# A change to a kernel

A Trainium2 kernel in raw Bass. Each change is traced through the code before it is run; then its result is given, and at the end why.

## The inputs

From the reference program:

~~~python
D_MODEL = 1024
BATCH = 1
SEQ = 512
DEPTH = 2
GRID_W = 64
CTX_LEN = 256
MIX_WIDTH = D_MODEL
F_GROUPS = 4
F_CH = MIX_WIDTH // 2 // F_GROUPS
F_WIDTH = F_GROUPS * F_CH
H_DIFF = 4
DH = MIX_WIDTH // 2 // H_DIFF // 2
DV = 2 * DH
QK_WIDTH = H_DIFF * 2 * DH
ATT_WIDTH = H_DIFF * DV
F0 = 0
Q0 = F0 + F_WIDTH
K0 = Q0 + QK_WIDTH
V0 = K0 + QK_WIDTH
G0 = V0 + ATT_WIDTH
EVEN_IN = G0 + MIX_WIDTH
CONV_WIDTH = MIX_WIDTH
CONV_K = 3
ODD_IN = 4 * CONV_WIDTH
N_EVEN = (DEPTH + 1) // 2
N_ODD = DEPTH // 2
ROPE_BASE = 10000.0
Q_BLOCK = 128
EPS = 1e-6
ATTN_SCALE = DH ** -0.5
HEAD_DIM = 64
A_HEADS = 8
A_KV = 2
B_HEADS = 8
B_KV = 2
C_HEADS = 16
D_FF = 2816
WINDOW = 128
NA_KH = 8
NA_KW = 16
ROPE_THETA = 10000.0
EVEN_IN_2 = (A_HEADS + 2 * A_KV + B_HEADS + 2 * B_KV) * HEAD_DIM
EVEN_OUT = (A_HEADS + B_HEADS) * HEAD_DIM
ODD_IN_2 = 3 * C_HEADS * HEAD_DIM
ODD_OUT = C_HEADS * HEAD_DIM
NEG_INF = -1e30
_drawn_inputs = setup_inputs
def setup_inputs(seed=0):
    out = dict(first_inputs(seed))
    for name, value in second_inputs(seed + 1).items():
        if name != "x":
            out[name + "_2"] = value
    return out
def setup_inputs(seed=0):
    import zlib
    import numpy as np
    out = dict(_drawn_inputs(seed))
    spreads = {}
    factors = {'even_q_norm': 8.0,
     'even_k_norm': 8.0,
     'even_lambda_q1': 8.0,
     'even_subln': 6.927,
     'mix_norm_2': 2.692,
     'a_q_norm_2': 8.0,
     'a_k_norm_2': 8.0,
     'b_sink_2': 64.0,
     'c_rel_bias_2': 7.107}
    for name, (base, spread) in spreads.items():
        noise = np.random.default_rng([zlib.crc32(name.encode()), seed]).standard_normal(out[name].shape)
        drawn = base * np.exp(spread * noise) if base else spread * noise
        out[name] = __import__('jax').numpy.asarray(drawn.astype(out[name].dtype))
    for name, factor in factors.items():
        out[name] = (out[name] * factor).astype(out[name].dtype)
    return out
~~~

## The kernel

This version passes the check below. Parts that the changes do not touch are left out, as marked.

~~~python
import math
from contextlib import ExitStack
import concourse.bass as bass
from concourse import mybir
import numpy as np
P = 128
F32 = mybir.dt.float32
F32R = mybir.dt.float32r
ALU = mybir.AluOpType
ACT = mybir.ActivationFunctionType
AX = mybir.AxisListType
D = 1024
TOK = 512
CTX = 256
KEYS = TOK + CTX
DH = 64
# ... lines 17 to 51 left out
CALLS = []
# ... lines 53 to 64 left out
def calls_before(c, what):
    return sum(1 for x in CALLS[:c] if (x[2] is not None if what == "norm" else x[4]))
# ... lines 67 to 69 left out
def build(nc, wstream, vecs, lams, xt, ctxt, cmat, rope, dft, wmask, nmask, nbias, out):
    with ExitStack() as ctx:
        def sb(name, shape, dt=F32):
            return ctx.enter_context(nc.sbuf_tensor(name, shape, dt))
        def sem(name):
            return ctx.enter_context(nc.semaphore(name))
# ... lines 76 to 78 left out
        ar = sb("ar", [P, 30720], F32R)
# ... lines 80 to 89 left out
        pb = ctx.enter_context(nc.psum_tensor("pb", [P, 8, 512], F32))
        ident, ones, bones, by_pairs, by_partners = (mat[:, i, :] for i in range(5))
# ... lines 92 to 94 left out
        def area(off, a, b):
            return ar[:, off:off + a * b].rearrange("p (a b) -> p a b", a=a)
# ... lines 97 to 115 left out
        E_VP = [[ar[:, o:o + 8 * P].rearrange("p (s k c) -> p s k c", s=2, k=4)
                 for o in (8192 + 6144 * g + 5120, 20480 + 1024 * g)] for g in range(2)]
        E_PT = [[area(4096 * b + 2048 * s, 4, TOK) for s in range(2)] for b in range(2)]
        Y2 = [area(22528 + 4096 * s, KT, TOK) for s in range(2)]
        O_V = ar[:, 8192:17408].rearrange("p (z k q c) -> p z k q c", z=18, k=4, q=2)
        O_Y = [[ar[:, 8192 + 1024 * hp + TOK * s:8192 + 1024 * hp + TOK * (s + 1)] for hp in range(KT)] for s in range(2)]
# ... lines 122 to 148 left out
        def half_side(w):
            return [s for s in (w - 6, w - 5, w - 4)
                    if 0 <= s < 32 and s + 2 + late(s) + (s > 0 and s % 4 == 0) == w]
# ... lines 152 to 156 left out
        def weights(part, n, t=0):
            if isinstance(t, int) and t == 0 and n in OWN_HOME:
                return ar[:, OWN_HOME[n] + GW * part:OWN_HOME[n] + GW * (part + 1)]
            return W[part][:, n % SPLIT, :]
        OWN_HOME.update({SPL0["odd2_out"] + 2 + i: 17408 + 2 * GW * i for i in range(4)})
        OUT_BANKS = (0, 1, 4, 5, 0, 1, 2, 3)
        OWN_HOME.update({SPL0["even_out"] + 2 + i: 14336 + 2 * GW * i for i in range(5)})
# ... lines 164 to 169 stand in the diff
            c = 64 + GAINS.index(name) + (4 if partner else 0)
            return tiny[:, c:c + 1]
        def axial(ap):
            return ap.rearrange("p (h c x) -> p h x c", c=2, x=32)
        def rotated(c):
            return pb[:, ROT_BANKS[calls_before(c, "rope") % 2], :]
# ... lines 176 to 194 left out
        s_fab_hi, s_fab_lo = sem("fourier_ab_hi"), sem("fourier_ab_lo")
        s_fo = sem("fourier_out")
# ... lines 197 to 202 stand in the diff
        s_xr, s_even, s_odd = sem("x_times_root"), sem("n0_even_tiles"), sem("n0_odd_tiles")
        s_vhi, s_vlo, s_vt = sem("v_hi"), sem("v_lo"), sem("v_turned")
# ... lines 205 to 213 left out
        at = {n: sem("attn_" + n) for n in ("s", "mx", "e", "r", "p0", "p", "t", "hi", "lo", "o", "ob", "osq", "oss",
                                            "oln", "ors", "y", "yhi", "ylo", "dg", "oad", "c")}
        bt = {n: sem("attn2_" + n) for n in ("s", "mx", "e", "sink", "r", "p", "t", "hi", "lo", "o", "yhi", "ylo")}
        ct = {n: sem("attn3_" + n) for n in ("s", "mx", "e", "p", "t", "hi", "lo", "o", "yhi", "y0", "ylo", "qk_hi", "bm", "r")}
        ht = {n: sem("conv_" + n) for n in ("s", "yhi", "ylo")}
# ... lines 219 to 232 left out
        LATER = {"n2": ("ffn1_g", 0), "n3": ("mix_g", 0), "n4": ("ffn2_g", 0), "n5": ("ffn1_g", 8), "n6x": ("mix_g", 8), "n7": ("ffn2_g", 8)}
        LAST_SQUARE = ("n1", "n8")
        def norm0(norm, what):
# ... lines 236 to 245 left out
            return sum(of(k) for k in NORMS[:NORMS.index(norm)])
# ... lines 247 to 292 left out
        def _(pool):
            pool.memset(still[:, :], 0.0).then_inc(s_still, 1)
            pool.wait_ge(s_still, 1)
            def split(g, n, t=0, guard=True, pairs=False, after=None):
# ... lines 297 to 302 left out
                if guard:
                    pool.wait_ge(s_group, t * RAW + (n - SPLIT + 1) if after is None else after)
# ... lines 305 to 307 left out
                pool.tensor_tensor(lo, src, hi.bitcast(F32), ALU.subtract).then_inc(s_split, 1)
# ... lines 309 to 325 left out
            def sinks(w):
                if w >= 16 + 4:
                    pool.wait_ge(bt["e"], 2 * (w - 4) + 2)
                else:
                    pool.wait_ge(bt["t"], 2 * (w - 4) + 2)
                for side in range(2):
                    h = 4 * side + (w % 16) // 4
                    pool.tensor_tensor(tb[:, P_ROWS[w % 4][side], SINK:SINK + 1], vcol("sink", h), still[:, 1:2],
                                       ALU.add).then_inc(bt["sink"], 1)
            def bias_mask(w):
# ... lines 336 to 342 left out
                for side in range(2):
                    b0 = 3 * P * side + first
                    pool.tensor_tensor(O_P[2 * (w % 5) + side][:, 0:n], masks[:, at_mask:at_mask + n],
                                       bias_buffer(hp)[:, b0:b0 + n], ALU.subtract).then_inc(ct["bm"], 1)
            for seg, groups in SEGMENTS:
# ... lines 348 to 380 left out
                if seg == "even2_out":
                    split(g0, n0)
                    for w in range(32):
# ... lines 384 to 388 left out
                        pool.wait_ge(bt["r"], w + 1)
                        for side in range(2):
                            p = tb[:, P_ROWS[w % 4][side], (0 if w < 16 else SINK - n):(n if w < 16 else SINK)]
                            pool.tensor_scalar(p, p, tiny[:, 40 + 2 * (w % 4) + side:41 + 2 * (w % 4) + side], 1.0,
                                               ALU.mult, ALU.mult).then_inc(bt["p"], 1)
# ... lines 394 to 427 left out
        def _(pe):
# ... lines 429 to 473 left out
            def sum_squares_late(norm, bank=7):
# ... lines 475 to 477 left out
                pe.matmul(pb[:, bank, :], ones, sq[(KT - 1) % 2], start=False, stop=True).then_inc(ns["ss"], 1)
            def sum_squares(norm, bank=7, n=TOK):
                pe.wait_ge(ns["acc"], norm0(norm, "acc") + KT)
                pe.matmul(pb[:, bank, 0:n], ones, acc[:, 0:n], start=True, stop=True).then_inc(ns["ss"], 1)
            def h_ready(norm, part="lo"):
                return lambda k: pe.wait_ge(ns[part], norm0(norm, part) + k + 1)
# ... lines 484 to 512 left out
            def fold_rows(src, bank):
                for q in range(4):
                    mm = pe.matmul(pb[:, bank, 8 * q:8 * q + 8], src[:, q * P:(q + 1) * P], fold, start=True, stop=True)
# ... lines 516 to 538 left out
            def fourier2(g):
# ... lines 540 to 542 left out
                elif g == 0:
                    pe.wait_ge(ns["rs"], norm0("n0c", "rs") + 1)
                for t in range(4):
                    for part in range(2):
                        for i, (a, b) in enumerate(PASSES):
                            mm = pe.matmul(pb[:, 6 + g % 2, HALF * (t // 2):HALF * (t // 2) + HALF],
                                           FAB[g % 2][a][:, t, part * P:(part + 1) * P],
                                           DFTN[part][b][:, t, :], start=(t % 2 == 0 and part == 0 and i == 0),
                                           stop=(t % 2 == 1 and part == 1 and i == 2))
# ... lines 552 to 558 left out
                if 2 <= m < 6:
                    fourier2(m - 2)
            def qk_extra(c):
# ... lines 562 to 568 stand in the diff
            for m in range(4):
                n = SPL0["k"] + m
                bank_free(TILE0["k"] + m)
# ... lines 572 to 597 left out
            for i in range(4):
                n = SPL0["v"] + i
                arrived(n)
                for kk in range(2):
                    k = 2 * i + kk
                    for t in (3, 4, 0, 1, 2, 5) if k == KT - 1 else range(6):
                        if k == 0 and t == 3:
                            pe.wait_ge(s_qm, 11)
                        if k == 0 and t == 5:
                            pe.wait_ge(s_ev, TILE0["v"])
                        for q, (a, b) in enumerate(PASSES):
                            mm = pe.matmul(pb[:, VA_BANKS[t], :], HA[a][:, k, t * P:(t + 1) * P],
                                           W[b][:, n % SPLIT, kk * TOK:(kk + 1) * TOK],
                                           start=(k == 0 and q == 0), stop=(k == KT - 1 and q == 2))
# ... lines 612 to 616 left out
            def scores_a(u):
# ... lines 618 to 621 left out
                for i, (a, b) in enumerate(PASSES):
                    for n0, n1, bank in ((0, TOK, 4), (TOK, KEYS, 5)):
                        for m in range(2):
                            rows = slice(64 * m, 64 * m + 64)
                            mm = pe.matmul(pb[:, bank + 2 * m, 0:n1 - n0], QA[a][rows, h, t * P:(t + 1) * P],
# ... lines 627 to 629 left out
            def turn_a(u):
                pe.wait_ge(at["p"], u + 1)
                for half in range(2):
                    if u >= 1:
                        pe.wait_ge(at["lo"], 2 * (u - 1) + half + 1)
                    elif half == 0:
# ... lines 636 to 640 left out
            def values_a(p, part):
                h, t0 = p // 2, 2 * (p % 2) * P
                if part == 0:
# ... lines 644 to 646 left out
                for k in range(3 * part, 3 * part + 3):
# ... lines 648 to 650 left out
                if part == 1:
# ... lines 652 to 656 left out
            def even_out_part(m, k0, k1):
# ... lines 658 to 661 left out
                for k in range(k0, k1):
                    pe.wait_ge(at["ylo"], k + 1)
# ... lines 664 to 671 left out
            for u in range(21):
                if u < 16:
                    scores_a(u)
                if 2 <= u < 18:
                    if u - 1 in SUMS_AT:
                        pe.wait_ge(at["oln"], SUMS_AT.index(u - 1) + 1)
# ... lines 678 to 692 left out
                if u in SUMS_AT:
                    if u == 20:
                        even_out_part(1, 0, 3)
                    out_sums_a(SUMS_AT.index(u))
# ... lines 697 to 715 left out
            for m in range(8):
                bank_free(TILE0["odd_out"] + m)
                group(m % 4, SPL0["odd_out"] + m, lambda b, k: YO[b][:, k, :],
                      (lambda k: pe.wait_ge(ht["ylo"], k + 1)) if m == 0 else None)
# ... lines 720 to 738 left out
            ffn("ffn0")
            def even2_tile(m):
# ... lines 741 to 746 stand in the diff
                group(m % 4, SPL0["even2"] + m, lambda b, k: H[b][:, k, :], h_ready("n3") if m == 0 else None,
                      middle=extras)
# ... lines 749 to 759 left out
            def scores_b(w):
                g, i, j = pair_b(w)
                if 2 <= w < 18:
                    pe.wait_ge(bt["e"], 2 * (w - 2) + 2)
                elif w >= 18:
                    pe.wait_ge(bt["mx"], w - 1)
                lo, hi = (0, 4) if g == 0 else (chunks_of(j)[0], chunks_of(j)[-1] + 1)
                for q, (a, b) in enumerate(PASSES):
                    for side in range(2):
# ... lines 769 to 772 left out
                        if q == 2:
                            mm.then_inc(bt["s"], 1)
            def turn_b(w):
                g, i, j = pair_b(w)
                for side in range(2):
                    n = 2 * w + side
                    pe.wait_ge(bt["p"], n + 1)
                    if n >= 3:
                        pe.wait_ge(bt["lo"], n - 2)
# ... lines 782 to 786 left out
                    mm.then_inc(bt["t"], 1)
            GLOBAL = [[(k, 2 * half, 2 * half + 2) for k in range(4)] for half in range(2)]
            BANDED = [[(1, 0, 2), (0, 0, 2), (2, 1, 2)], [(2, 2, 4), (3, 2, 4), (1, 2, 3)]]
            def values_b(half, side):
                head = half // 2
                g = head // 4
                pe.wait_ge(bt["lo"], 4 * half + 2 + side + 1)
                if side == 0 and half % 2 == 0 and head >= 1:
                    pe.wait_ge(bt["ylo"], head)
# ... lines 796 to 802 left out
                if side == 1:
                    mm.then_inc(bt["o"], 1)
            pe.wait_ge(s_ev, TILE0["even2"] + 10)
            pe.wait_ge(s_qlo, 17)
            def out_piece(m, k0, k1):
                arrived(SPL0["even2_out"] + m)
                for k in range(k0, k1):
                    pe.wait_ge(bt["ylo"], k + 1)
                    for i, (a, b) in enumerate(PASSES):
                        mm = pe.matmul(pb[:, m, :], weights(a, SPL0["even2_out"] + m)[:, k * P:(k + 1) * P],
                                       Y2[b][:, k, :], start=(k == 0 and i == 0), stop=(k == KT - 1 and i == 2))
                if k1 == KT:
                    mm.then_inc(s_group, 1)
            for w in range(32 + 5):
# ... lines 817 to 836 left out
                if w == 34:
                    pe.wait_ge(bt["mx"], 31)
# ... lines 839 to 897 left out
            def values_c(half, side):
                hp, which = divmod(half, 2)
                pe.wait_ge(ct["lo"], 4 * half + 2 + side + 1)
                if side == 0 and half >= 1:
                    pe.wait_ge(ct["ylo"], 2 * half)
# ... lines 903 to 923 left out
            def out_c(m, k):
# ... lines 925 to 931 left out
                pe.wait_ge(ct["ylo"], 4 * k + 4)
# ... lines 933 to 963 left out
        def _(act):
# ... lines 965 to 967 left out
            def norm_square(norm, k, src, n=TOK):
                if k >= 2:
                    act.wait_ge(ns["acc"], norm0(norm, "acc") + k - 1)
                act.activation(sq[k % 2][:, 0:n], src, ACT.Square).then_inc(ns["sq"], 1)
# ... lines 972 to 979 left out
            def norm_hi(norm, k, dst, t_in, shift=None):
                act.wait_ge(ns["t"], norm0(norm, "t") + k + 1)
                if shift is None:
                    act.activation(dst, t_in, ACT.Copy).then_inc(ns["hi"], 1)
# ... lines 984 to 1003 left out
            act.activation(tb[:, 2, :], pb[:, 0, :], ACT.Copy).then_inc(s_row, 1)
# ... lines 1005 to 1029 left out
            for m in range(3, 8):
                gate_silu(m)
                if m == 3:
                    act.wait_ge(s_ld["dftc"], 16)
                    act.activation(DFTC[0], nb[:, 0, 0:256], ACT.Copy).then_inc(s_dft_hi, 1)
                if m in (4, 5):
                    act.wait_ge(s_ld["dft"], 16)
                    act.activation(flat(DFTN[m - 4][0]), flat(tb[:, 2 * (m - 4):2 * (m - 4) + 2, :]), ACT.Copy)\
                        .then_inc(s_dft_hi, 1)
            act.preload_act_table_set(LN_EXP)
            for m in range(6):
                if m < 4:
# ... lines 1042 to 1044 left out
                    act.activation(FU[m % 2][0], pb[:, m % 4, :], ACT.Copy).then_inc(s_fu_hi, 1)
                if 1 <= m < 5:
                    g = m - 1
                    for half in range(2):
                        act.wait_ge(s_f1, 2 * g + half + 1)
                        if g >= 2:
                            act.wait_ge(s_f2, g - 1)
                        act.activation(FAB[g % 2][0][:, 2 * half:2 * half + 2, :].rearrange("p a b -> p (a b)"),
# ... lines 1053 to 1058 stand in the diff
                for i in range(4):
                    to, of = 32 * i, 32 * (i ^ 1)
                    ins = act.activation(out[to:to + 32, :], pb[of:of + 32, bank, :], ACT.Copy,
                                         scale=1.0 if i % 2 else -1.0)
                ins.then_inc(s_qrot, 1)
            def qk_root(c):
                n = CALLS[c][5]
# ... lines 1066 to 1068 left out
                else:
                    act.wait_ge(s_qss, calls_before(c, "norm") + 1)
                    act.activation(sd[:, 0:n], pb[:, 6 if n == TOK else 5, 0:n], ACT.Ln, scale=1.0 / DH, bias=eps_col)\
                        .then_inc(s_qrs, 1)
                act.wait_ge(s_qrs, 2 * calls_before(c, "norm") + 1)
                act.activation(nb[:, 4, 0:n], sd[:, 0:n], ACT.Exp, scale=-0.5).then_inc(s_qrs, 1)
            def qk_hi_part(c, dst):
                act.wait_ge(s_qm, c + 1)
# ... lines 1077 to 1082 stand in the diff
                qk_square(2 * m, m % 4)
                qk_square(2 * m + 1, (m + 2) % 4)
                qk_rotate(2 * m, m % 4)
# ... lines 1086 to 1097 left out
            for n, t in enumerate((3, 4, 0, 1, 2, 5)):
# ... lines 1099 to 1102 left out
                act.activation(VA[0][:, t, :], pb[:, VA_BANKS[t], :], ACT.Copy).then_inc(s_vhi, 1)
            def turned_hi(v, half):
                act.wait_ge(at["t"], 2 * v + half + 1)
                act.activation(PTA[v // 2 % 2][0][:, 3 * half:3 * half + 3, (v % 2) * P:(v % 2) * P + P],
                               pb[:, 2 + half, 0:3 * P].rearrange("p (a b) -> p a b", a=3),
                               ACT.Copy).then_inc(at["hi"], 1)
            for u in range(23):
                if u == 16:
                    act.wait_ge(s_ada, COUNT["ada0"] + COUNT["ada1"])
                    act.activation(tb[:, 7, :], pb[:, 0, :], ACT.Copy).then_inc(s_row, 1)
                if u >= 8 and u % 4 == 0 and u < 21:
                    h = (u - 8) // 4
                    act.wait_ge(at["o"], 2 * h + 2)
                    act.activation(nb[:, 1, :], pb[:, 1, :], ACT.Square).then_inc(at["osq"], 1)
                if u - 1 in SUMS_AT:
                    h = SUMS_AT.index(u - 1)
# ... lines 1119 to 1122 left out
                if u - 2 in SUMS_AT:
                    h = SUMS_AT.index(u - 2)
                    act.wait_ge(at["y"], h + 1)
                    act.activation(YA[0][:, 4 + h, :], nb[:, 4, :], ACT.Copy).then_inc(at["yhi"], 1)
# ... lines 1127 to 1145 left out
                if 1 <= u < 5:
                    act.activation(YA[0][:, u - 1, :], x[:, u - 1, :], ACT.Copy).then_inc(at["yhi"], 1)
            act.wait_ge(at["ylo"], 8)
            act.dma_start(x[:, :, :], xt).then_inc(s_ld["x2"], 16)
            def next_norm(norm, m, evacuated):
                act.wait_ge(s_ev, evacuated)
                if norm == "n6":
                    act.activation(col_order(H[0][:, m, :]), by_column(x[:, m, :]), ACT.Copy,
                                   scale=vcol("mix_g", 8 + m)).then_inc(ns["hi"], 1)
                if norm in LATER:
                    gain, i = LATER[norm]
                    scale = vec[:, VEC[gain] + i + m:VEC[gain] + i + m + 1] if isinstance(m, int) else \
                        vec[:, bass.ds(m + (VEC[gain] + i), 1)]
                    act.activation(tile(H[0], m), xtile(m), ACT.Copy, scale=scale).then_inc(ns["hi"], 1)
            def tail(norm, tile0):
# ... lines 1161 to 1165 left out
                elif norm != "n3":
                    norm_rstd(norm)
            def hi_tiles(norm, shift=None, permute=False):
                for k in range(KT):
# ... lines 1170 to 1175 left out
                    if shift is None:
                        act.activation(dst, src, ACT.Copy).then_inc(ns["hi"], 1)
# ... lines 1178 to 1182 left out
            with act.Fori(0, 8) as t:
# ... lines 1184 to 1186 left out
                act.activation(tile(YO[0], t), tb[:, 6, :], ACT.Copy).then_inc(ht["yhi"], 1)
            act.preload_act_table_set(LN_EXP)
            tail("n2", TILE0["odd_out"])
            def ffn(name):
                t0, i, nxt = TILE0[name], FFN_NUM[name], FFN_NEXT[name]
                with act.Fori(0, JT // 2) as t:
                    for j in range(2):
# ... lines 1194 to 1196 left out
                        act.activation(tile(A_FFN[0], t * 2 + j), tb[:, 6 + j, :], ACT.Copy)\
# ... lines 1198 to 1201 left out
            dest = {0: E_Q[0][0][:, 0, :], 1: E_Q[0][0][:, 1, :], 2: E_Q[0][0][:, 2, :], 3: E_Q[0][0][:, 3, :],
                    4: E_K[0][0], 5: E_K[1][0], 6: E_Q[1][0][:, 0, :], 7: E_Q[1][0][:, 1, :],
                    8: E_Q[1][0][:, 2, :], 9: E_Q[1][0][:, 3, :]}
# ... lines 1205 to 1210 stand in the diff
                if m > 0:
                    qk_hi_part(c - 1, dest[m - 1])
                if CALLS[c][2] is not None:
                    qk_root(c)
                if m == 0:
                    act.wait_ge(s_eps, 1)
                    act.wait_ge(s_qrs, 2 * calls_before(c, "norm") + 2)
# ... lines 1218 to 1222 left out
            def v_hi(i):
                act.wait_ge(s_vt, i + 1)
                act.wait_ge(s_zero, 2 * (i + 1))
                for side in range(2):
                    cols = slice(64 * side, 64 * side + 64)
                    act.activation(E_VP[i][0][:, side, :, cols],
# ... lines 1229 to 1234 stand in the diff
                    if v % 2 == 0 and v >= 4:
                        act.wait_ge(bt["o"], v // 2 - 1)
                    for side in range(2):
                        n = 2 * v + side
                        act.wait_ge(bt["t"], n + 1)
# ... lines 1240 to 1250 stand in the diff
                    act.wait_ge(bt["mx"], w + 1)
                    if w == 3:
                        act.wait_ge(s_vt, 2)
                    if g == 1:
                        act.wait_ge(bt["sink"], 2 * (w - 16) + 2)
                    elif w >= 4:
                        act.wait_ge(bt["t"], 2 * (w - 4) + 2)
                    for side in range(2):
                        p, col = tb[:, P_ROWS[w % 4][side], (0 if g == 0 else SINK - n):(n if g == 0 else SINK + 1)], \
                            2 * (w % 4) + side
                        act.activation(p, pb[:, S_BANKS[w % 2][side], 0:n] if g == 0 else p, ACT.Exp,
                                       bias=tiny[:, 8 + col:9 + col], accum_out=tiny[:, 16 + col:17 + col])\
                            .then_inc(bt["e"], 1)
# ... lines 1264 to 1270 left out
            def v_rows_hi(half):
                act.wait_ge(s_group, SPL0["odd2_v"] + 4 * half + 4)
                for t in range(4):
                    act.activation(O_V[:, 8 * half + 2:8 * half + 10, t, 0, :],
                                   pb[:, 4 * half + t, :].rearrange("p (z c) -> p z c", z=8), ACT.Copy,
# ... lines 1276 to 1286 left out
            def qk_hi(m):
# ... lines 1288 to 1291 left out
                act.activation(O_QK[i % 2][w][0], pb[:, m % 2, :], ACT.Copy, scale=-SCALE if w == 0 else 1.0)\
# ... lines 1293 to 1297 left out
            for w in range(32 + 5):
                if w % 2 == 1 and (w + 3) // 2 < 16:
                    qk_hi((w + 3) // 2)
                if w >= 6 and w % 2 == 0:
# ... lines 1302 to 1304 left out
                    for side in range(2):
                        rows = slice(64 * side, 64 * side + 64)
                        act.activation(O_Y[0][hp][rows, 2 * P * which:2 * P * (which + 1)],
                                       pb[0:64, 7, 2 * P * side:2 * P * (side + 1)], ACT.Copy).then_inc(ct["yhi"], 1)
                if 1 <= w < 33:
                    v = w - 1
                    act.wait_ge(ct["r"], v + 1)
                    for side in range(2):
                        p, col = O_P[2 * (v % 5) + side][:, 0:P * len(chunks_of(v % 4))], 40 + 2 * (v % 4) + side
                        act.activation(p, p, ACT.Copy, scale=tiny[:, col:col + 1]).then_inc(ct["p"], 1)
                if 2 <= w < 34:
# ... lines 1316 to 1320 left out
                    for side in range(2):
                        n = 2 * v + side
                        act.wait_ge(ct["t"], n + 1)
                        act.activation(O_PT[side][0][:, c0:c0 + cs, j * P:(j + 1) * P],
                                       pb[:, CT_BANKS[n % 3], 0:cs * P].rearrange("p (a b) -> p a b", a=cs),
                                       ACT.Copy).then_inc(ct["hi"], 1)
# ... lines 1327 to 1342 left out
        def _(dve):
# ... lines 1344 to 1386 left out
            def norm_lo(norm, k, dst_lo, dst_hi, t_buf, shift=None):
                dve.wait_ge(ns["hi"], norm0(norm, "hi") + k + 1)
                if shift is None:
                    dve.wait_ge(ns["t"], norm0(norm, "t") + k + 1)
                    dve.tensor_tensor(dst_lo, t_buf, dst_hi, ALU.subtract).then_inc(ns["lo"], 1)
# ... lines 1392 to 1401 left out
            def n0_lo(k):
                dve.wait_ge(s_odd if k % 2 else s_even, k // 2 + 1)
                dve.wait_ge(ns["hi"], k + 1)
                dve.tensor_tensor(HA[1][:, k, 0:TOK], pb[:, 2 + k % 2, :], HA[0][:, k, 0:TOK].bitcast(F32),
                                  ALU.subtract).then_inc(ns["lo"], 1)
# ... lines 1407 to 1432 left out
            dve.tensor_tensor(DFTC[1], nb[:, 0, 0:256], DFTC[0].bitcast(F32), ALU.subtract).then_inc(s_dft_lo, 1)
            for i in range(2):
                dve.wait_ge(s_dft_hi, 2 + i)
                dve.tensor_tensor(flat(DFTN[i][1]), flat(tb[:, 2 * i:2 * i + 2, :]), flat(DFTN[i][0]).bitcast(F32),
                                  ALU.subtract)\
                    .then_inc(s_dft_lo, 1)
            for m in range(6):
                if m < 4:
# ... lines 1441 to 1443 left out
                    dve.tensor_tensor(FU[m % 2][1], pb[:, m % 4, :], FU[m % 2][0].bitcast(F32), ALU.subtract)\
                        .then_inc(s_ev, 1)
                if 1 <= m < 5:
                    g = m - 1
                    for half in range(2):
# ... lines 1449 to 1451 left out
                        dve.tensor_tensor(dst[1], pb[:, 4 + half, :], dst[0].bitcast(F32), ALU.subtract)\
                            .then_inc(s_fab_lo, 1)
                if m >= 2:
# ... lines 1455 to 1459 left out
                    link(dve.tensor_tensor(tb[:, 4, HALF:TOK], even, tb[:, 5, 0:HALF], ALU.subtract))
                    dve.tensor_tensor(x[:, g, :], tb[:, 4, :], x[:, g, :], ALU.mult).then_inc(s_fo, 1)
            def qk_gain(c, bank):
                _, _, gain, scale, roped, n = CALLS[c]
                if gain is not None:
                    scale = gain_of(gain)
                if c >= 2:
                    dve.wait_ge(s_qm, c if roped else c - 1)
                if not roped:
                    dve.wait_ge(s_qsq, calls_before(c, "norm") + 1)
                    dve.tensor_scalar(tb[:, 5, 0:n], pb[:, bank, 0:n], scale, None, ALU.mult).then_inc(s_qcx, 1)
                    return
                dve.wait_ge(s_qrot, calls_before(c, "rope") + 1)
                if c == 0:
# ... lines 1474 to 1479 stand in the diff
                    dve.tensor_scalar(tb[:, 5, :], pb[:, 5, :], EPS / D, EPS * EPS, ALU.mult, ALU.add)\
                        .then_inc(s_eps, 1)
                    dve.wait_ge(s_eps, 1)
                else:
                    dve.wait_ge(s_qrs, 2 * calls_before(c, "norm"))
                    dve.wait_ge(ns["rs"], norm0("n3", "rs") + 1)
                dve.wait_ge(s_qss, calls_before(c, "norm") + 1)
                dve.scalar_tensor_tensor(sd, pb[:, 6, :], 1.0 / DH, tb[:, 5, :], ALU.mult, ALU.add).then_inc(s_qms, 1)
            def qk_done(c, evacuated):
                _, _, gain, scale, roped, n = CALLS[c]
                if c >= 12 and gain is not None:
# ... lines 1491 to 1493 left out
                if roped:
                    table = 0 if gain is not None else 2
                    by = gain_of(gain, partner=True) if gain is not None else scale
                    link(dve.scalar_tensor_tensor(rotated(c), rotated(c), by, rt[:, table + 1, :], ALU.mult, ALU.mult))
                    if gain is not None:
# ... lines 1499 to 1502 left out
                if gain is not None:
                    dve.wait_ge(s_qrs, 2 * calls_before(c, "norm") + 2)
# ... lines 1505 to 1508 left out
            def qk_lo_part(c, hi, lo):
                dve.wait_ge(s_qhi, c + 1)
                dve.tensor_tensor(lo, tb[:, 4, 0:CALLS[c][5]], hi.bitcast(F32), ALU.subtract).then_inc(s_qlo, 1)
            for m in range(4):
# ... lines 1513 to 1515 left out
                    qk_lo_part(2 * m - 1, KA[0][:, m - 1, TOK:KEYS], KA[1][:, m - 1, TOK:KEYS])
                qk_done(2 * m, TILE0["k"] + m + 1)
# ... lines 1518 to 1523 stand in the diff
                else:
                    qk_lo_part(7 + m, QA[0][:, m - 1, :], QA[1][:, m - 1, :])
                qk_done(8 + m, TILE0["q"] + m + 1)
            qk_lo_part(11, QA[0][:, 3, :], QA[1][:, 3, :])
            def v_part_lo(n):
                t = (3, 4, 0, 1, 2, 5)[n]
                bank = VA_BANKS[t]
                dve.wait_ge(s_vhi, n + 1)
                dve.tensor_tensor(VA[1][:, t, :], pb[:, bank, :], VA[0][:, t, :].bitcast(F32), ALU.subtract)\
                    .then_inc(s_ev if bank < 4 else s_vlo, 1)
            def gated(h):
                dve.wait_ge(at["osq"], h + 1)
                dve.wait_ge(at["ylo"], 4 + h)
# ... lines 1537 to 1543 left out
            def turned_lo(v, half):
                cols = slice((v % 2) * P, (v % 2) * P + P)
                dst = [PTA[v // 2 % 2][part][:, 3 * half:3 * half + 3, cols] for part in range(2)]
                dve.wait_ge(at["hi"], 2 * v + half + 1)
                dve.tensor_tensor(dst[1], pb[:, 2 + half, 0:3 * P].rearrange("p (a b) -> p a b", a=3),
                                  dst[0].bitcast(F32), ALU.subtract).then_inc(at["lo"], 1)
            for n in range(3):
                v_part_lo(n)
            for u in range(23):
                head = (u - 8) // 4 if u >= 8 and u % 4 == 0 and u < 21 else None
                if head is not None and head < 3:
                    gated(head)
# ... lines 1556 to 1563 left out
                if u == 0:
# ... lines 1565 to 1573 left out
                    link(dve.tensor_tensor(tiny[:, 6:7], tiny[:, 5:6], tiny[:, 4:5], ALU.subtract))
                    dve.tensor_scalar(tiny[:, 6:7], tiny[:, 6:7], -LAM_INIT, None, ALU.add).then_inc(s_lam, 1)
                if head == 3:
                    eps_added(head)
                    gated(head)
                if 2 <= u < 18:
                    turned_lo(u - 2, 0)
                if u - 1 in SUMS_AT:
                    h = SUMS_AT.index(u - 1)
# ... lines 1583 to 1586 left out
                if u - 2 in SUMS_AT:
                    h = SUMS_AT.index(u - 2)
                    dve.wait_ge(at["yhi"], 4 + h + 1)
                    dve.tensor_tensor(YA[1][:, 4 + h, :], nb[:, 4, :], YA[0][:, 4 + h, :].bitcast(F32),
                                      ALU.subtract).then_inc(at["ylo"], 1)
# ... lines 1592 to 1598 left out
                if 2 <= u < 6:
                    dve.wait_ge(at["yhi"], u - 1)
                    dve.tensor_tensor(YA[1][:, u - 2, :], x[:, u - 2, :], YA[0][:, u - 2, :].bitcast(F32),
                                      ALU.subtract).then_inc(at["ylo"], 1)
# ... lines 1603 to 1616 left out
            def tail(norm, seg, groups_per_tile, group0, tile0, scale, permute=False, bank0=0, banks=None):
                for m in range(8):
# ... lines 1619 to 1628 left out
                    if norm in LATER:
                        gain, i = LATER[norm]
# ... lines 1631 to 1640 left out
            def norm_tiles(norm, scale, shift=None, permute=False):
                dve.wait_ge(ns["rs"], norm0(norm, "rs") + 1)
                root, t_buf = (pb[:, 4, :], pb[:, 5:7, :]) if norm == "n1" else (rstd, tb[:, 0:2, :])
                for k in range(KT + 1):
                    if k < KT:
                        norm_now(norm, k, x[:, k, :], root, scale(k), t_buf[:, k % 2, :])
                    if k >= 1:
# ... lines 1648 to 1654 left out
                        norm_lo(norm, q, lo, hi, t_in, None if shift is None else shift(q))
# ... lines 1656 to 1662 left out
            with dve.Fori(0, 8) as t:
# ... lines 1664 to 1685 left out
                dve.wait_ge(ht["yhi"], t + 1)
                dve.tensor_tensor(tile(YO[1], t), tb[:, 6, :], tile(YO[0], t).bitcast(F32), ALU.subtract)\
                    .then_inc(ht["ylo"], 1)
            chain[0] += 8 * LINKS
            tail("n2", "odd_out", 1, SPL0["odd_out"], TILE0["odd_out"], lambda m: par[:, 72 + m:73 + m])
            def ffn(name):
                n0, t0, i = SPL0[name], TILE0[name], FFN_NUM[name]
                dve.wait_ge(ns["rs"], norm0(FFN_X[name], "rs") + 1)
                with dve.Fori(0, JT // 2) as t:
                    for j in range(2):
# ... lines 1696 to 1704 left out
                        dve.tensor_tensor(tile(A_FFN[1], t * 2 + j), tb[:, 6 + j, :],
                                          tile(A_FFN[0], t * 2 + j).bitcast(F32), ALU.subtract)\
# ... lines 1707 to 1716 left out
            for m in range(11):
                dve.wait_ge(s_group, SPL0["even2"] + m + 1)
                if m == 5:
                    dve.wait_ge(s_table, 2)
                if m == 10:
# ... lines 1722 to 1727 stand in the diff
                    qk_done(c, TILE0["even2"] + m + 1)
                    c += 1
# ... lines 1730 to 1732 left out
            def v_lo(i):
                dve.wait_ge(s_vhi, 6 + 2 * i + 2)
                for side in range(2):
                    cols = slice(64 * side, 64 * side + 64)
                    dve.tensor_tensor(E_VP[i][1][:, side, :, cols],
                                      pb[:, V_BANKS[i], :].rearrange("p (k c) -> p k c", k=4)[:, :, cols],
                                      E_VP[i][0][:, side, :, cols].bitcast(F32), ALU.subtract).then_inc(s_vlo, 1)
# ... lines 1740 to 1742 left out
            def reciprocals(v):
                c = 2 * (v % 4)
                dve.wait_ge(bt["e"], 2 * v + 2)
                dve.reciprocal(tiny[:, 40 + c:42 + c], tiny[:, 16 + c:18 + c]).then_inc(bt["r"], 1)
            for w in range(32 + 6):
                if 1 <= w < 17 and w != 2:
                    reciprocals(w - 1)
                if w < 32:
                    g, i, j, c = w // 16, (w % 16) // 4, w % 4, 2 * (w % 4)
                    dve.wait_ge(bt["s"], 2 * w + 2)
                    s0, s1 = S_BANKS[w % 2]
                    if g == 0:
                        dve.tensor_reduce(tiny[:, 8 + c:10 + c], pb[:, s0:s1 + 1, :], AX.X, ALU.max, negate=True)\
                            .then_inc(bt["mx"], 1)
                    else:
# ... lines 1758 to 1761 left out
                        dve.wait_ge(bt["t"], 2 * (w - 4) + 2)
# ... lines 1763 to 1768 left out
                        dve.scalar_tensor_tensor(tiny[:, 8 + c:10 + c], tiny[:, b:b + 2], -1.0, minus_sink[:, :, i],
                                                 ALU.mult, ALU.min).then_inc(bt["mx"], 1)
                if 17 <= w < 33:
                    reciprocals(w - 1)
                if w == 1:
                    v_lo(0)
                    reciprocals(1)
# ... lines 1776 to 1781 stand in the diff
                    for side in range(2):
                        n = 2 * v + side
                        dst = [E_PT[side][part][:, c0:c0 + cs, j * P:(j + 1) * P] for part in range(2)]
# ... lines 1785 to 1796 stand in the diff
            def v_rows_lo(half):
                for t in range(4):
                    dve.wait_ge(s_vhi, 10 + 4 * half + t + 1)
                    dst = [O_V[:, 8 * half + 2:8 * half + 10, t, s, :] for s in range(2)]
                    dve.scalar_tensor_tensor(dst[1], pb[:, 4 * half + t, :].rearrange("p (z c) -> p z c", z=8),
                                             rcol[:, t:t + 1], dst[0].bitcast(F32), ALU.mult, ALU.subtract)\
# ... lines 1803 to 1805 left out
            def qk_lo(m):
                i, w = divmod(m, 2)
                dve.wait_ge(ct["qk_hi"], m + 1)
                dve.scalar_tensor_tensor(O_QK[i % 2][w][1], pb[:, m % 2, :], -SCALE if w == 0 else 1.0,
                                         O_QK[i % 2][w][0].bitcast(F32), ALU.mult, ALU.subtract)\
# ... lines 1811 to 1813 left out
            for w in range(32 + 5):
                if w % 2 == 1 and (w + 3) // 2 < 16:
                    qk_lo((w + 3) // 2)
                if w >= 6 and w % 2 == 0:
                    half = (w - 6) // 2
                    hp, which = divmod(half, 2)
                    dve.wait_ge(ct["yhi"], 2 * half + 2)
                    cols = slice(2 * P * which, 2 * P * (which + 1))
                    for side in range(2):
                        rows = slice(64 * side, 64 * side + 64)
                        dve.tensor_tensor(nb[rows, 2, 0:2 * P], pb[0:64, 7, 2 * P * side:2 * P * (side + 1)],
                                          O_Y[0][hp][rows, cols].bitcast(F32), ALU.subtract).then_inc(ct["y0"], 1)
                    for side in range(2):
                        rows = slice(64 * side, 64 * side + 64)
                        dve.wait_ge(ct["y0"], 2 * half + side + 1)
                        dve.tensor_tensor(O_Y[1][hp][rows, cols], pb[64:128, 7, 2 * P * side:2 * P * (side + 1)],
                                          nb[rows, 2, 0:2 * P], ALU.add).then_inc(ct["ylo"], 1)
# ... lines 1831 to 1839 left out
                if 2 <= w < 34:
# ... lines 1841 to 1843 left out
                    for side in range(2):
                        dst = [O_PT[side][part][:, c0:c0 + cs, j * P:(j + 1) * P] for part in range(2)]
                        n = 2 * v + side
                        dve.wait_ge(ct["hi"], n + 1)
                        dve.tensor_tensor(dst[1], pb[:, CT_BANKS[n % 3], 0:cs * P].rearrange("p (a b) -> p a b", a=cs),
                                          dst[0].bitcast(F32), ALU.subtract).then_inc(ct["lo"], 1)
# ... lines 1850 to 1860 left out
def constants():
    f = np.float32
    ident, ones = np.eye(P, dtype=f), np.ones((P, P), f)
    head = np.kron(np.eye(2, dtype=f), np.ones((DH, DH), f))
# ... lines 1865 to 1882 left out
    norm = 1.0 / math.sqrt(TOK * P)
# ... lines 1884 to 1974 left out
~~~

## The check

Each version is built for the chip and then run in the instruction-level simulator with its race detector on. The run must end, and the outputs must be finite and agree with the reference within bounds. A version can fail by a data race, a semaphore race, a deadlock, NaN or inf, wrong values, a read of memory that it has not written, or a refusal by the build. The simulator fills memory that was never written with NaN and refuses most reads of bytes that still belong to an earlier tile.

## Change 1, to the kernel above

~~~diff
--- before.py
+++ after.py
@@ -164,6 +164,13 @@
         OWN_HOME.update({SPL0["odd_in"] + 2 + i: 24576 + 2 * GW * i for i in range(2)})
         OWN_HOME.update({SPL0["gate_in"] + 2 + i: 22528 + 2 * GW * i for i in range(2)})
         ROT_BANKS = (4, 7)
+        SPLIT_CALLS = tuple(c for c in range(8, len(CALLS)) if CALLS[c][2] is not None)
+        def squares(c, part):
+            o = (12288 if c < 12 else 22528) + TOK * part
+            return ar[:, o:o + TOK]
+        def bones_r(c):
+            o = (12288 if c < 12 else 22528) + 2 * TOK
+            return ar[:, o:o + P]
         VA_BANKS = (0, 1, 2, 4, 5, 3)
         GAINS = ("q_g", "k_g", "aq_g", "ak_g")
         def gain_of(name, partner=False):
@@ -197,6 +204,7 @@
         s_qsq, s_qss, s_qrot = sem("qk_square"), sem("qk_sums"), sem("qk_rotated")
         s_qrs, s_qm, s_qhi, s_qlo = sem("qk_rstd"), sem("qk_done"), sem("qk_hi"), sem("qk_lo")
         s_qcx = sem("k_ctx_evacuated")
+        s_sqp, s_sqlo, s_bones = sem("squares_in_psum"), sem("squares_lo"), sem("head_ones_rounded")
         s_gains = sem("gains_by_partition")
         s_vrows = sem("v_rows_multiplied")
         s_turn = sem("mask_sign_turned")
@@ -562,7 +570,12 @@
                 _, _, gain, _, roped, n = CALLS[c]
                 if c == 0:
                     pe.wait_ge(s_fo, 4)
-                if gain is not None:
+                if c in SPLIT_CALLS:
+                    pe.wait_ge(s_bones, 1 if c < 12 else 2)
+                    pe.wait_ge(s_sqlo, SPLIT_CALLS.index(c) + 1)
+                    pe.matmul(pb[:, 6, :], bones_r(c), squares(c, 0), start=True, stop=False)
+                    pe.matmul(pb[:, 6, :], bones_r(c), squares(c, 1), start=False, stop=True).then_inc(s_qss, 1)
+                elif gain is not None:
                     pe.wait_ge(s_qsq, calls_before(c, "norm") + 1)
                     pe.matmul(pb[:, 6 if n == TOK else 5, 0:n], bones, sq[n != TOK][:, 0:n],
                               start=True, stop=True).then_inc(s_qss, 1)
@@ -741,6 +754,7 @@
                 bank_free(TILE0["even2"] + m)
                 def extras():
                     if m == 1:
+                        pe.wait_ge(s_sqlo, SPLIT_CALLS.index(12) + 1)
                         sum_squares("n3", 5)
                     if 1 <= m <= 10:
                         qk_extra(12 + m - 1)
@@ -1053,6 +1067,14 @@
                                        pb[:, 4 + half, :], ACT.Copy).then_inc(s_fab_hi, 1)
             def qk_square(c, bank):
                 n = CALLS[c][5]
+                if c in SPLIT_CALLS:
+                    i = SPLIT_CALLS.index(c)
+                    if i > 0:
+                        act.wait_ge(s_sqlo, i)
+                        act.wait_ge(s_qss, calls_before(c, "norm"))
+                    act.activation(pb[:, 5, :], pb[:, bank, :], ACT.Square).then_inc(s_sqp, 1)
+                    act.activation(squares(c, 0), pb[:, bank, :], ACT.Square).then_inc(s_qsq, 1)
+                    return
                 act.activation(sq[n != TOK][:, 0:n], pb[:, bank, 0:n], ACT.Square).then_inc(s_qsq, 1)
             def qk_rotate(c, bank):
                 out = rotated(c)
@@ -1077,6 +1099,7 @@
                 act.activation(dst, tb[:, 4, 0:CALLS[c][5]], ACT.Copy).then_inc(s_qhi, 1)
             act.wait_ge(s_f2, 4)
             act.dma_start(tb[:, 7, 0:256], lams).then_inc(s_ld["lams"], 16)
+            act.activation(bones_r(8), bones, ACT.Copy).then_inc(s_bones, 1)
             act.wait_ge(s_fo, 4)
             for m in range(4):
                 act.wait_ge(s_group, SPL0["k"] + m + 1)
@@ -1205,6 +1228,8 @@
             c = 12
             for m in range(10):
                 act.wait_ge(s_group, SPL0["even2"] + m + 1)
+                if m == 0:
+                    act.activation(bones_r(12), bones, ACT.Copy).then_inc(s_bones, 1)
                 if CALLS[c][2] is not None:
                     qk_square(c, m % 4)
                 qk_rotate(c, m % 4)
@@ -1229,6 +1254,11 @@
                                    pb[:, V_BANKS[i], :].rearrange("p (k c) -> p k c", k=4)[:, :, cols], ACT.Copy)\
                         .then_inc(s_vhi, 1)
             for w in range(32 + 6):
+                for s in half_side(w - 1):
+                    if s % 4 == 3:
+                        head = s // 4
+                        act.wait_ge(bt["o"], 2 * head + 2)
+                        act.activation(Y2[0][:, head, :], pb[:, 2, :], ACT.Copy).then_inc(bt["yhi"], 1)
                 for v in pair_late(w):
                     j = v % 4
                     c0, cs = (0, 4) if v < 16 else (chunks_of(j)[0], len(chunks_of(j)))
@@ -1240,11 +1270,6 @@
                         act.activation(E_PT[side][0][:, c0:c0 + cs, j * P:(j + 1) * P],
                                        pb[:, T_BANKS[n % 3], 0:cs * P].rearrange("p (a b) -> p a b", a=cs),
                                        ACT.Copy).then_inc(bt["hi"], 1)
-                for s in half_side(w - 1):
-                    if s % 4 == 3:
-                        head = s // 4
-                        act.wait_ge(bt["o"], 2 * head + 2)
-                        act.activation(Y2[0][:, head, :], pb[:, 2, :], ACT.Copy).then_inc(bt["yhi"], 1)
                 if w < 32:
                     g, j = w // 16, w % 4
                     n = TOK if g == 0 else P * len(chunks_of(j))
@@ -1474,6 +1499,12 @@
                     dve.wait_ge(s_ld["rope"], 16)
                 dve.scalar_tensor_tensor(tb[:, 1, :], pb[:, bank, :], scale, rt[:, 0 if gain is not None else 2, :],
                                          ALU.mult, ALU.mult).then_inc(s_ev, 1)
+            def square_lo(c):
+                i = SPLIT_CALLS.index(c)
+                dve.wait_ge(s_sqp, i + 1)
+                dve.wait_ge(s_qsq, calls_before(c, "norm") + 1)
+                dve.tensor_tensor(squares(c, 1), pb[:, 5, :], squares(c, 0).bitcast(F32), ALU.subtract)\
+                    .then_inc(s_sqlo, 1)
             def qk_mean(c):
                 if c == 12:
                     dve.wait_ge(ns["ss"], norm0("n3", "ss") + 1)
@@ -1518,6 +1549,7 @@
                 qk_lo_part(2 * m, KA[0][:, m, 0:TOK], KA[1][:, m, 0:TOK])
                 qk_done(2 * m + 1, m + 1)
             for m in range(4):
+                square_lo(8 + m)
                 qk_gain(8 + m, m % 4)
                 if m == 0:
                     qk_lo_part(7, KA[0][:, 3, TOK:KEYS], KA[1][:, 3, TOK:KEYS])
@@ -1722,6 +1754,8 @@
                     v_copy(0)
                     qk_lo_part(21, *dest[9])
                 else:
+                    if c in SPLIT_CALLS:
+                        square_lo(c)
                     qk_gain(c, m % 4)
                     if m > 0:
                         qk_lo_part(c - 1, *dest[m - 1])
@@ -1776,6 +1810,12 @@
                     v_copy(1)
                 if w == 3:
                     v_lo(1)
+                for s in half_side(w - 1):
+                    if s % 4 == 3:
+                        head = s // 4
+                        dve.wait_ge(bt["yhi"], head + 1)
+                        dve.tensor_tensor(Y2[1][:, head, :], pb[:, 2, :], Y2[0][:, head, :].bitcast(F32),
+                                          ALU.subtract).then_inc(bt["ylo"], 1)
                 for v in pair_late(w):
                     j = v % 4
                     c0, cs = (0, 4) if v < 16 else (chunks_of(j)[0], len(chunks_of(j)))
@@ -1785,12 +1825,6 @@
                         dve.wait_ge(bt["hi"], n + 1)
                         dve.tensor_tensor(dst[1], pb[:, T_BANKS[n % 3], 0:cs * P].rearrange("p (a b) -> p a b", a=cs),
                                           dst[0].bitcast(F32), ALU.subtract).then_inc(bt["lo"], 1)
-                for s in half_side(w - 1):
-                    if s % 4 == 3:
-                        head = s // 4
-                        dve.wait_ge(bt["yhi"], head + 1)
-                        dve.tensor_tensor(Y2[1][:, head, :], pb[:, 2, :], Y2[0][:, head, :].bitcast(F32),
-                                          ALU.subtract).then_inc(bt["ylo"], 1)
             tail("n4", "even2_out", 1, SPL0["even2_out"], TILE0["even2_out"], lambda m: 1.0)
             ffn("ffn1")
             ffn("ffn2")
~~~

### Trace

1. Hunks, in order.
 - Helpers: adds `SPLIT_CALLS`, `squares(c, part)` and `bones_r(c)` in `ar` at 12288 (c < 12) or 22528.
 - Semaphores: adds `s_sqp`, `s_sqlo` and `s_bones`.
 - `qk_extra`: two F32R matmuls into bank 6 for split calls.
 - even2 `extras` at m == 1: a wait on `s_sqlo` before `sum_squares("n3", 5)`.
 - `qk_square`: writes bank 5 and `squares(c, 0)`.
 - ACT: two `bones_r` copies.
 - ACT attention loop: the Y2[0] copy moves ahead of `pair_late`.
 - DVE: `square_lo` defined, and called in the q loop and in even2.
 - DVE attention loop: the Y2[1] subtraction moves ahead of `pair_late`.

2. Indices. Calls 8 to 11 are the first q tiles, so `SPLIT_CALLS.index` gives 0 to 3. `CALLS[c][2]` decides for c >= 12; call 12 must be present, because `qk_mean` treats it as a norm call, and it is index 4. Its wait in `extras` is therefore `s_sqlo >= 5`. Each split call increments `s_sqp`, `s_qsq`, `s_sqlo` and `s_qss` once, and `calls_before` still counts `s_qsq` and `s_qss` correctly, since each norm call still gives one increment of each.

3. Operands. ACT reads `pb[:, bank, :]` and writes fp32 to PSUM bank 5, a legal 4-byte write. The second activation writes F32R in SBUF. DVE's `square_lo` has one PSUM and one SBUF input, which respects the one-PSUM-input rule in the Trainium skill's PSUM page. The PE operands `bones_r(c)` and `squares(c, part)` are both slices of `ar`, F32R, written by instructions. The bank 6 output is 512 fp32, one bank. The first matmul has `start=True`, the second `start=False`, so hi and lo parts add. `bones` holds zeros and ones, exact after rounding.

4. Is the value right? Bank 5 keeps the unrounded square, `squares(c, 0)` the rounded one, and DVE forms `pb[:, 5, :]` minus hi. Their sum times `bones_r` is the sum of squares. `qk_mean` and `qk_root` read bank 6 as before. No value fault.

5. Call 8 on bank 5. With i = 0 there is no wait. The previous users are context sums: call 7 has n != TOK, PE writes `pb[:, 5, 0:n]`, and ACT's `qk_root` reads it with Ln. The Exp after it waits `s_qrs >= 2 * calls_before + 1`, so Ln has completed once Exp starts. DVE's `qk_done(7)` runs in the k loop before `square_lo(8)` and waits for that Exp. The ACT placement of root 7 is in lines left out; the printed DVE order is consistent with it ending the k loop. That leaves nothing printed that races.

6. Calls 9 and 11 on ACT. `qk_square(9)` waits `s_sqlo >= 1` (bank 5 and hi read by DVE) and `s_qss >= 9` (PE has read both parts of call 8). `qk_square(11)` waits `s_sqlo >= 3` and `s_qss >= 11`. DVE's overwrite of `squares(c, 1)` waits `s_sqp >= i + 1`, which follows that `s_qss` wait on ACT. No cycle among these waits: PE's extra for call c needs `s_sqlo` i + 1, which needs ACT's square c, which needs the extra for c - 1.

7. First V matmuls. `VA_BANKS[4]` is 5, so at k = 0, t = 4 PE writes bank 5. The last wait before it is `s_qm >= 11`, at t == 3, and that increment comes from `qk_done(10)`, before `square_lo(11)` on DVE. Does call 11 still own bank 5? If `qk_extra(11)` is issued ahead of that matmul, its `pe.wait_ge(s_sqlo, SPLIT_CALLS.index(c) + 1)` is 4 and covers ACT's write and DVE's read. The call site of `qk_extra(11)` lies in lines left out, either 572 to 597 or 612 to 616. This cannot be charged as a fault on printed lines, but it is the largest doubt.

8. Memory at 12288. `squares` covers 12288 to 13312 and `bones_r` 13312 to 13440. `bones_r(8)` is written after `s_f2 >= 4`, so all Fourier matmuls are done; `squares` comes after `s_fo >= 4` and a q group. `even_out` homes begin at 14336, clear of it. The homes of HA, KA and QA are left out. VA is evacuated only after V groups, later on PE than the reads if step 7's order holds.

9. Memory at 22528. `E_VP` pieces end at 20480 + 1024 + 1024 = 22528, so the new area just touches them. `bones_r(12)` lies at 23552 to 23680, inside Y2[0], which is first written after the heads' values, long after the last split call. Older FFN data: ACT writes after `s_group` for even2 tile 0, and PE issued the ffn0 matmuls earlier; the PSUM page states matmuls complete in program order. PE cannot use the second copy early, because `s_bones` must be 2.

10. Bank 5 in even2. ACT squares call 12 at m = 0, and DVE reads it, giving `s_sqlo` 5. PE at m = 1 waits for 5, then writes the n3 sum. DVE's `qk_mean(12)` reads bank 5 with `s_eps`, and ACT waits `s_eps >= 1` before going on to m = 1 and `qk_square(13)`. So the three owners follow each other. Could PE block ACT? ACT at m = 0 needs only even2 group 0, which precedes the m = 1 wait.

11. Moved Y2 blocks. Take head 0, s = 3. PE issues its values at iteration P, where `half_side(P)` holds 3; ACT and DVE handle it at P + 1. ACT now waits `bt["o"] >= 2` before its `pair_late(P + 1)` work. PE's values for s = 3 need `bt["lo"] >= 4`, using half 1: 4 + 2 + 1 + 1 = 8, correcting that figure, so pair 3 both sides. Side 0 of the same half, s = 2, needs 7, one iteration earlier, so pair 3 is already turned by iteration P unless ACT lags.

12. Could PE need ACT's later turn before those values? `turn_b(v)` needs `lo >= 2v - 1`, up to pair v - 1 side 0, an earlier turn. `pair_late` is left out, but the values were scheduled by `s + 2 + late(s)`, behind the turns. For the last head, s = 31, the handling iteration is at most 37, within `range(32 + 6)`. DVE waits `bt["yhi"] >= head + 1`, produced by ACT before its own turns, and the reciprocals precede it on DVE. Bank 2 is still protected by `pe.wait_ge(bt["ylo"], head)`. The order of increments in each semaphore is unchanged.

13. Weighing. No printed line gives a fault. The riskiest new access is ACT and DVE on bank 5. For call 12 it closes with `pe.wait_ge(s_sqlo, SPLIT_CALLS.index(12) + 1)` and `act.wait_ge(s_eps, 1)`; for call 11 it rests on the unseen place of `qk_extra(11)`. A data race there would be the first failure if the place is late. The forecast is a pass.

Verdict before the run: it passes the check (chance of passing: 76 in 100).

### Result

The version failed with a data race.

~~~text
PsumBankConflict: PSUM bank conflict (core 0): PE WRITE(pb) and the earlier Activation WRITE(pb) both use PSUM bank 5, partitions 0-31, and nothing orders them: the earlier instruction is Activation instruction #150 and engine PE is only synchronized with Activation instructions through #149.
Prior Instruction I-10158 : ACT Activation wait:S[qk_sums]>=11 out=[dt.float32@pb_set+2560:[[4096, 128], [1, 512]]] in=[dt.float32@pb_set+1536:[[4096, 128], [1, 512]], 0, 1, 0] func=ActivationFunctionType.Square  update:S[squares_in_psum]++1
Current Instruction I-2881 :  PE Matmult out=[dt.float32@pb_set+2560:[[4096, 128], [1, 512]]] in=[dt.float32r@w_hi_set:[[2048, 128], [1, 512]], dt.float32r@ar_set+512:[[30720, 128], [1, 128]]] start_tensor_calc=True stop_tensor_calc=False tile_size=(128, 128) tile_position=(0, 0) 
~~~

## Trying a fix

Step 7 found it: PE's first `VA_BANKS[4]` matmul writes bank 5 (`pb_set+2560`) with no wait later than `s_qm >= 11`, while Activation #150, waiting `qk_sums >= 11`, is call 11's square. PE must wait for `s_sqlo` 4, which also covers DVE's read.

~~~diff
--- before.py
+++ after.py
@@ -617,4 +617,6 @@
                         if k == 0 and t == 3:
                             pe.wait_ge(s_qm, 11)
+                        if k == 0 and t == 4:
+                            pe.wait_ge(s_sqlo, SPLIT_CALLS.index(11) + 1)
                         if k == 0 and t == 5:
                             pe.wait_ge(s_ev, TILE0["v"])
~~~

`square_lo(11)` increments `s_sqlo` to 4 after `s_sqp` 4, so ACT's write and DVE's read of bank 5 both precede the matmul. No cycle shows: call 11's square needs `s_qss` 11 and `s_sqlo` 3, both reached before `qk_done(10)` lets PE past `s_qm >= 11`. The even2 wait already guards the same bank. A left-out owner of 12288 or 22528, or the moved Y2 blocks, could still hide a second fault. Chance of passing: 82 in 100.

The patched version passed the check.

The run confirms the cause: with the wait at t == 4 all the checks pass; the patched version was not run on a chip. The patch cures the fault and adds no more order than bank 5 needs, since ACT's write and DVE's read must both precede the matmul. The change stays whole. The ACT lines that call `qk_square(11)` are left out, so that the new wait closes no cycle rests on the run as well as on the printed waits. No other printed place needs the same mend.

## Why change 1 failed

Two engines that touch one PSUM bank and quadrant must be ordered by a semaphore; the Trainium skill's PSUM page gives this rule. Before the change, full-width squares went to `sq` in SBUF, so ACT did not write bank 5 for call 11, and the V loop's waits had no such write to cover.

On a chip an overlap raises `PSUM_COLLISION`; without overlap PE could still overwrite the square before DVE subtracts. Whether timing brings that about is not run.

The trace in hindsight. Step 7 found the place, then let it go: "This cannot be charged as a fault on printed lines". It left open that `qk_extra(11)` might precede the V matmul. The message settles that it does not: the extra's own wait for `s_sqlo` 4 would have ordered PE after that square. The printed `s_qm >= 11` could not stand in for it, since it is met by call 10, whose rotated copy is in bank 4, the bank of t == 3. Step 13's "No printed line gives a fault" therefore led to the wrong verdict.

Step 10 holds for even2: `act.wait_ge(s_eps, 1)` is met by the DVE instruction that reads bank 5, so that hand-over is ordered. Its "ACT at m = 0 needs only even2 group 0" is too broad: that pass also waits for `s_eps`, which follows PE's n3 sum at m == 1. No cycle results, because ACT issues call 12's square before it waits for `s_eps`. Step 11 first gives a wrong figure, 4, and then corrects it: side 1 of half 1 (s = 3) needs `bt["lo"]` 8 and side 0 (s = 2) needs 7, each head having two halves of two sides.

To carry over. When a change adds a read or a write of a PSUM bank, take the accesses of the same bank and quadrant by other engines, before it and after it, and check that the waits order each pair, counting the call number each semaphore value stands for.
